# A change to a kernel

A Trainium2 kernel in raw Bass. Each change is traced through the code before it is run; then its result is given, and at the end why.

## The inputs

From the reference program:

~~~python
D_MODEL = 1024
BATCH = 1
SEQ = 512
DEPTH = 1
DEC_BATCH = 8
DEC_SEQ = 8
PAST_LEN = 2048
PAGE_SIZE = 128
ATT_WIDTH = D_MODEL // 2
SSM_WIDTH = D_MODEL - ATT_WIDTH
HEAD_DIM = 64
N_HEADS = ATT_WIDTH // HEAD_DIM
BRANCHES = ((128, 1), (512, 4), (2048, 16))
MAX_WINDOW = 2048
BLK = 128
SSM_GROUP = 16
N_SSM_GROUPS = SSM_WIDTH // SSM_GROUP
SSM_STATE = 64
DT_MIN = 0.001
DT_MAX = 0.1
PEER_HEADS = 8
N_KEYS = 128
N_EXPERTS = N_KEYS * N_KEYS
PEER_TOPK = 16
D_KEY = 256
PEER_BLOCK = 128
PLE_DIM = 256
ALPHA = (2 * DEPTH) ** 0.25
BETA = (8 * DEPTH) ** -0.25
LN_EPS = 1e-5
kernel_name = "hybrid_s5_dilated_peer_decoder_step"
~~~

The reference program's inputs, by name, type and shape:

~~~text
x_prompt: float32 [1, 512, 1024]
x_sample: float32 [8, 8, 1024]
cache_k: float32 [1, 8, 2048, 8, 64]
cache_v: float32 [1, 8, 2048, 8, 64]
state_ssm_re: float32 [1, 8, 32, 64]
state_ssm_im: float32 [1, 8, 32, 64]
p_prompt: float32 [1, 1, 512, 256]
p_sample: float32 [1, 8, 8, 256]
w_in: float32 [1, 1024, 2048]
b_in: float32 [1, 2048]
lam_re: float32 [1, 32, 64]
lam_im: float32 [1, 32, 64]
log_dt: float32 [1, 32]
ssm_b_re: float32 [1, 32, 64, 16]
ssm_b_im: float32 [1, 32, 64, 16]
ssm_c_re: float32 [1, 32, 16, 64]
ssm_c_im: float32 [1, 32, 16, 64]
ssm_d: float32 [1, 32, 16]
w_glu: float32 [1, 512, 512]
b_glu: float32 [1, 512]
g_att_out: float32 [1, 512]
g_ssm_out: float32 [1, 512]
w_out: float32 [1, 1024, 1024]
b_out: float32 [1, 1024]
ln1_g: float32 [1, 1024]
ln1_b: float32 [1, 1024]
w_pq: float32 [1, 1024, 2048]
sub_keys1: float32 [1, 128, 128]
sub_keys2: float32 [1, 128, 128]
peer_u: float32 [1, 16384, 1024]
peer_v: float32 [1, 16384, 1024]
w_ple: float32 [1, 256, 1024]
w_ple_gate: float32 [1, 1024, 1024]
ln2_g: float32 [1, 1024]
ln2_b: float32 [1, 1024]
~~~

## The kernel

This version passes the check below. Parts that the changes do not touch are left out, as marked.

~~~python
from contextlib import ExitStack
import numpy as np
import concourse.bass as bass
from concourse import mybir
F32 = mybir.dt.float32
U32 = mybir.dt.uint32
ALU = mybir.AluOpType
ACT = mybir.ActivationFunctionType
AX = mybir.AxisListType
P = 128
D = 1024
DC = D // P
AW = 512
CT = AW // P
NH, HD = 8, 64
SEQ, NB, NT = 512, 8, 8
ST = NB * NT
TOK = SEQ + ST
QB = SEQ // P
BLOCKS = QB + 1
PAST = 2048
BRANCHES = ((128, 1), (512, 4), (2048, 16))
NG, GC, NS = 32, 16, 64
SJ = NG * NS // P
COLD = (PAST - 512) // 2
NK = COLD + 512
KT = NK // P
SK = NK + ST
PLE = 256
PH, PK = 8, 16
EXP = PH * PK
NKEY = 128
ALPHA = 2.0 ** 0.25
EPS = 1e-5
RING = 8
HALF = RING // 2
PAIR = 2
TG = 32
SG = P // TG
STEPS = QB * EXP + EXP // 2
TWO_PI = 2.0 * np.pi
TP_HI = 6.28125
TP_LO = TWO_PI - TP_HI
FIRST_BANKS = 1024
WIDE = TOK // 2
ROUND = 1.5 * 2.0 ** 23
NEG = -3.0e38
def column(i, at, n):
    return slice(i * RING + at, i * RING + at + n) if isinstance(i, int) else bass.ds(i * RING + at, n)
def block_of(half_turn):
    return half_turn * HALF // EXP
def token_groups(h):
    b, at = divmod(h, 2 * EXP // RING)
    if b == QB:
        return [at] * HALF if at < 2 else [0, 1, 0, 1]
    if at in (0, 1, 30, 31):
        g = 2 * (at % 2)
        return [g, g, g + 1, g + 1]
    return list(range(SG))
def spreads(b, x):
    return b < QB or x == 0
def spread_count(b):
    return 8 * b if b < BLOCKS else 8 * QB + 4
def turns(engine, h0, h1, half_turn):
    if h0 % 2 and h0 < h1:
        half_turn(h0 // 2, 1)
        h0 += 1
    if h1 - h0 >= 4:
        with engine.Fori(h0 // 2, h1 // 2) as i:
            for x in range(2):
                half_turn(i, x)
        h0 = h1 // 2 * 2
    for h in range(h0, h1):
        half_turn(h // 2, h % 2)
def tokens_of(b):
    return b * P, (P if b < QB else ST)
def k_turn(b):
    return 2 * b - (b > 0)
def v_turn(b):
    return 2 * b + 2 - (b == NB - 1)
CACHE_TURNS = sorted([("k", b) for b in range(NB)] + [("v", b) for b in range(NB)],
                     key=lambda x: k_turn(x[1]) if x[0] == "k" else v_turn(x[1]))
PART_SLOT = [3, 0, 1, 2]
OUT_BANK = [0, 4, 4, 0, 4]
GLU_BEFORE = {NB - 3: 0, NB - 2: 2}
GLU_AFTER = {NB - 3: 1, NB - 2: 3}
SSM_OUT_AT = NB - 4
# ... lines 88 to 92 left out
    def experts(halves):
        nonlocal turn
        end = turn + halves
        while turn < end:
            at = turn % block
            upto = min(end, turn - at + next(x for x in (2, block - 2, block - 1, block) if x > at))
            order.append(("experts", turn, upto))
            turn = upto
# ... lines 101 to 121 left out
    def gate(b):
        experts(1)
        order.append(("gate_turn", b))
        experts(2)
        for half in range(2):
            order.append(("gate", b, half))
            experts(1)
            order.append(("gate_out", b, half))
            experts(2 if b < 2 else 3)
# ... lines 131 to 139 left out
ORDER = order_of_work()
def build(nc, A):
    ctx = ExitStack()
    with ctx:
        def sb(name, shape, dt=F32):
            return ctx.enter_context(nc.sbuf_tensor(name, shape, dt))
        def sem(name):
            return ctx.enter_context(nc.semaphore(name))
        W = sb("W", [P, 4, 4096])
        R = sb("R", [P, 16384])
        E = sb("E", [P, 19456])
        Wf = W[:, :, :].rearrange("p a b -> p (a b)")
        def view(base, at, *dims):
            n = int(np.prod(dims))
            v = base[:, at:at + n]
            if len(dims) == 2:
                v = v.rearrange("p (a b) -> p a b", a=dims[0])
            if len(dims) == 3:
                v = v.rearrange("p (a b c) -> p a b c", a=dims[0], b=dims[1])
            return v
# ... lines 160 to 170 left out
        small = sb("small", [P, 16])
        xT = view(E, 0, DC, TOK)
        mixT = xT
        qT = view(E, 4608, CT, TOK)
        kT = view(E, 6912, CT, TOK)
        uT = view(E, 9216, CT, TOK)
        vS = view(E, 11520, BLOCKS, AW)
        zT = view(E, 14080, CT, TOK)
        Craw = view(E, 17408, SJ, 2, 32)
        Csc = view(E, 18432, SJ, 2, 32)
# ... lines 181 to 209 left out
        keysT = view(E, 19040, 2, NKEY)
        pbias = view(R, 0, NH, SEQ)
        tc = view(R, 5120, SJ, P)
        ts = view(R, 7168, SJ, P)
        tm = view(R, 9216, SJ, P)
        wt = [view(R, 11264 + 1024 * i, 1024) for i in range(4)]
        rr = [view(R, 11264 + 512 * i, 4, P) for i in range(6)]
        turned = [[view(R, 14336 + 512 * c, 4, P) for c in range(4)],
                  [view(Wf, 8960 + 512 * c, 4, P) for c in range(4)]]
        Cneg = view(Wf, 11008, SJ, 32)
# ... lines 220 to 233 left out
        oS = view(Wf, 4096, P)
        sq = view(Wf, 8960, CT, TOK)
        sg = [view(Wf, 11264, TOK), view(R, 15360, TOK)]
        Bt = Wf[:, 3 * 4096:4 * 4096].rearrange("p (j x n) -> p j x n", j=SJ, x=2)
        glu = view(Wf, 3 * 4096, CT, 512)
        ple = view(Wf, 2 * 4096, 2, D)
        pT = view(Wf, 2 * 4096 + 2048, 2, TOK)
        sgm = view(Wf, 2 * 4096 + 3200, 512)
        gp = view(Wf, 3 * 4096, 2, D)
# ... lines 243 to 246 left out
        bank = ctx.enter_context(nc.psum_tensor("bank", [P, 8, 512], F32))
        bankf = bank[:, :, :].rearrange("p a b -> p (a b)")
        in_x = [sem("in_x0"), sem("in_x1")]
        in_lam, in_cols, in_const, in_ssm, in_pb, in_vrow = (
            sem(n) for n in ("in_lam", "in_cols", "in_const", "in_ssm", "in_pb", "in_vrow"))
        in_w = [sem(f"in_w{i}") for i in range(4)]
        in_Bt, in_sb, in_glu = sem("in_Bt"), sem("in_sb"), sem("in_glu")
        in_cache = [sem(f"in_cache{i}") for i in range(3)]
        in_w_first = sem("in_w_first")
        in_rows1, in_xr = sem("in_rows1"), sem("in_xr")
        in_out = [sem(f"in_out{i}") for i in range(2)]
        in_gate, in_rows2, in_keys, in_fold = sem("in_gate"), sem("in_rows2"), sem("in_keys"), sem("in_fold")
        in_pq = [sem(f"in_pq{i}") for i in range(4)]
        ysem, outs, kv_left = sem("ysem"), sem("outs"), sem("kv_left")
        os_zero, so_copied, so_turned = sem("os_zero"), sem("so_copied"), sem("so_turned")
        proj_full = sem("proj_full")
        q_done, k_done, v_done, u_done = (sem(n) for n in ("q_done", "k_done", "v_done", "u_done"))
        dve_chain, act_chain, pool_chain = sem("dve_chain"), sem("act_chain"), sem("pool_chain")
        trig_arg, trig_done, exp_done = sem("trig_arg"), sem("trig_done"), sem("exp_done")
        ssm_exp_in = sem("ssm_exp_in")
        tables_done = sem("tables_done")
        sc_full, sc_biased, p_ready, p_turned, pt_ready, o_full, o_normed, inverted = (
            sem(n) for n in ("sc_full", "sc_biased", "p_ready", "p_turned", "pt_ready", "o_full", "o_normed",
                             "inverted"))
        at_full, at_done = sem("at_full"), sem("at_done")
        bu_full, bu_used, hs_ready, y_full, y_used = (
            sem(n) for n in ("bu_full", "bu_used", "hs_ready", "y_full", "y_used"))
        ones_set, qblk_zero, qblk_set = sem("ones_set"), sem("qblk_zero"), sem("qblk_set")
        sbu_full, sbu_used, sx_ready, sy_full, sy_used = (
            sem(n) for n in ("sbu_full", "sbu_used", "sx_ready", "sy_full", "sy_used"))
        ss_full, ss_biased, sp_exp, sp_ready, sp_turned, spt_ready, so_full, so_used = (
            sem(n) for n in ("ss_full", "ss_biased", "sp_exp", "sp_ready", "sp_turned", "spt_ready", "so_full", "so_used"))
        z_ready, glu_full, sig_ready, mixed, sq_full, ssq_ready, rms_root = (
            sem(n) for n in ("z_ready", "glu_full", "sig_ready", "mixed", "sq_full", "ssq_ready", "rms_root"))
        out_full, out_used, var_ready, ln_root, h_ready = (
            sem(n) for n in ("out_full", "out_used", "var_ready", "ln_root", "h_ready"))
        ht_full, ht_ready, gate_full, gate_sig, gate_used = (
            sem(n) for n in ("ht_full", "ht_ready", "gate_full", "gate_sig", "gate_used"))
        cneg_set, ss_first, carried = sem("cneg_set"), sem("ss_first"), sem("carried")
        alpha_set, asc_ready = sem("alpha_set"), sem("asc_ready")
        pq_full, pq_ready, s_full, s_ready, s_used = (
            sem(n) for n in ("pq_full", "pq_ready", "s_full", "s_ready", "s_used"))
        gx_ready, gexp_done, picked, laid = (sem(n) for n in ("gx_ready", "gexp_done", "picked", "laid"))
        spread_full, hrep_ready = sem("spread_full"), sem("hrep_ready")
        staged, granted, slot_free, dotted, gelued, weighed, diagonal = (
            sem(n) for n in ("staged", "granted", "slot_free", "dotted", "gelued", "weighed", "diagonal"))
        landed = [sem(f"landed{r}") for r in range(RING)]
        y_var, y_root, y_made = sem("y_var"), sem("y_root"), sem("y_made")
        acc_used = sem("acc_used")
        PROJ = ([("q", c) for c in range(CT)] + [("k", c) for c in range(CT)]
                + [("v", b) for b in range(BLOCKS)] + [("u", c) for c in range(CT)])
        UNITS = [(qb, h) for qb in range(QB) for h in range(NH)]
        block = ctx.enter_context(nc.Block())
        @block.sync
        def _(sp):
            def load(dst, src, s):
                sp.dma_start(dst, src).then_inc(s, 16)
            def columns(w, c0, c1):
                return w.rearrange("p (c n) -> p c n", c=DC)[:, :, c0:c1]
# ... lines 306 to 320 left out
            sp.wait_ge(proj_full, CT)
            load(Bt, A["Bt"], in_Bt)
            sp.wait_ge(v_done, BLOCKS)
            for b in range(BLOCKS):
# ... lines 325 to 331 left out
            for n, (kind, b) in enumerate(CACHE_TURNS):
                if n == 1:
                    sp.wait_ge(y_used, 4 * QB)
                    sp.wait_ge(carried, 4 * QB)
                if n >= 3:
# ... lines 337 to 381 left out
            sp.wait_ge(outs, 16 * 3)
        @block.gpsimd
        def _(pool):
            n_link = [0]
            def link(ins):
                n_link[0] += 1
                ins.then_inc(pool_chain, 1)
                pool.wait_ge(pool_chain, n_link[0])
            tt = nc.gpsimd.tensor_tensor
            nc.gpsimd.memset(ones[:, :], 1.0).then_inc(ones_set, 1)
            pool.wait_ge(proj_full, len(PROJ))
            nc.gpsimd.memset(qblk.rearrange("p a b c -> p (a b c)"), 0.0).then_inc(qblk_zero, 1)
            def wide(k, n):
                return sm[:, k, :].unsqueeze(2).broadcast_to([P, SJ, n])
            for n in range(4 * QB):
                b, q = divmod(n, 4)
                j = slice(4 * q, 4 * q + 4)
                k, o = (0, 16) if b < QB - 1 else (10, 14)
                p_rc, p_is, p_rs, p_ic = (x[:, :, P - 1] for x in turned[n % 2])
                hl, hi = sm[:, 7, j], sm[:, 8, j]
                pool.wait_ge(hs_ready, n + 1)
                tt(hl, p_rc, p_is, ALU.subtract)
                link(tt(hi, p_rs, p_ic, ALU.add))
                tt(sm[:, 18, j], hl, sm[:, k, j], ALU.mult)
                tt(sm[:, 19, j], hi, sm[:, k + 1, j], ALU.mult)
                tt(sm[:, 12, j], hl, sm[:, k + 1, j], ALU.mult)
                link(tt(sm[:, 13, j], hi, sm[:, k, j], ALU.mult))
                tt(sm[:, o, j], sm[:, 18, j], sm[:, 19, j], ALU.subtract)
                tt(sm[:, o + 1, j], sm[:, 12, j], sm[:, 13, j], ALU.add).then_inc(carried, 1)
            pool.wait_ge(at_done, QB)
            nc.gpsimd.memset(oS, 0.0).then_inc(os_zero, 1)
            pool.wait_ge(tables_done, 1)
            pool.wait_ge(sbu_used, 2)
            link(tt(poolt1, xs[0], wide(10, ST), ALU.mult))
            link(tt(poolt2, xs[1], wide(11, ST), ALU.mult))
            link(tt(poolt1, poolt1, poolt2, ALU.subtract))
            link(tt(poolt2, xs[1], wide(10, ST), ALU.mult))
            link(tt(xs[1], xs[0], wide(11, ST), ALU.mult))
            link(tt(xs[1], xs[1], poolt2, ALU.add))
            link(nc.gpsimd.tensor_copy(xs[0], poolt1))
            vr, vi = (x.rearrange("p j (b t) -> p j b t", t=NT) for x in xs)
            u1, u2 = (x.rearrange("p j (a b) -> p a j b", b=NB) for x in (poolt1, poolt2))
            for t in range(NT):
# ... lines 425 to 435 left out
            nc.gpsimd.tensor_copy(xs_last[1], vi[:, :, :, NT - 1]).then_inc(sx_ready, 1)
            pool.wait_ge(out_full, BLOCKS)
            with pool.Fori(0, STEPS // RING) as i:
                for half in range(2):
                    pool.wait_ge(staged, 2 * i + half + 1)
                    for s in range(HALF):
                        r = half * HALF + s
                        pool.wait_ge(slot_free, i * RING + (r + 1))
                        pool.sem_inc(granted, 1)
                        pool.indirect_dma_start(
                            ring[r], None, A["uv"],
                            bass.IndirectOffsetOnAxis(ap=stage[:, half, s:s + 1], axis=0),
                        ).then_inc(landed[r], 16)
        @block.tensor
        def _(pe):
            mm = nc.tensor.matmul
            def wait_used(n):
                kind, c = PROJ[n]
                pe.wait_ge({"q": q_done, "k": k_done, "v": v_done, "u": u_done}[kind], c + 1)
            for n, (kind, c) in enumerate(PROJ):
# ... lines 456 to 466 left out
                if kind == "v":
                    t0, m = tokens_of(c)
                    for k in range(DC):
                        last = mm(a[0:m], xT[:, k, t0:t0 + m], w[:, k, :], start=(k == 0), stop=(k == DC - 1))
                else:
                    for x in range(2):
                        if n == 0:
                            pe.wait_ge(in_x[x], 16)
                        for k in range(DC):
                            last = mm(bank[:, 2 * (n % 2) + x, 0:WIDE], w[:, k, c * P:c * P + P],
                                      xT[:, k, x * WIDE:(x + 1) * WIDE], start=(k == 0), stop=(k == DC - 1))
                last.then_inc(proj_full, 1)
            def scores(i):
                qb, h = UNITS[i]
                p0, c = 64 * (h % 2), h // 2
                if i >= 2:
                    pe.wait_ge(sc_biased, i - 1)
                mm(bank[:, i % 2, 0:P * (qb + 1)], qT[p0:p0 + 64, c, qb * P:qb * P + P],
                   kT[p0:p0 + 64, c, 0:P * (qb + 1)], start=True, stop=True).then_inc(sc_full, 1)
            def turn_probs(i):
                qb, _ = UNITS[i]
                pe.wait_ge(p_ready, i + 1)
                if i >= 2:
                    pe.wait_ge(pt_ready, i - 1)
                for k in range(qb + 1):
                    last = nc.tensor.transpose(bank[:, 2 + i % 2, k * P:k * P + P],
                                               pbuf[:, i % 2, k * P:k * P + P], ident[:, :])
                last.then_inc(p_turned, 1)
            def values(i):
                qb, h = UNITS[i]
                pe.wait_ge(pt_ready, i + 1)
                if i >= 1:
                    pe.wait_ge(o_normed, i)
                o = bank[:, 4, 0:HD]
                for k in range(qb + 1):
                    last = mm(o, ptS[:, i % 2, k * P:k * P + P], vS[:, k, h * HD:h * HD + HD],
                              start=(k == 0), stop=(k == qb))
                last.then_inc(o_full, 1)
            def turn_att(qb):
                pe.wait_ge(o_normed, NH * (qb + 1))
                pe.wait_ge(y_used, 4 * (qb + 1))
                for c in range(CT):
                    last = nc.tensor.transpose(bank[:, 5, c * P:c * P + P],
                                               atok[:, qb % 2, c * P:c * P + P], ident[:, :])
                last.then_inc(at_full, 1)
            def ssm_in(n):
                b, q = divmod(n, 4)
                if n >= 1:
                    pe.wait_ge(bu_used, n)
                for x in range(2):
                    for j in range(4):
                        last = mm(bank[:, 6 + x, j * P:j * P + P], Bt[:, 4 * q + j, x, :],
                                  uT[:, q, b * P:b * P + P], start=True, stop=True)
                last.then_inc(bu_full, 1)
            def ssm_out(n):
                q = n % 4
                pe.wait_ge(hs_ready, n + 1)
                if n >= 1:
                    pe.wait_ge(y_used, n)
                if n >= 4 and n % 4 == 0:
                    pe.wait_ge(at_done, n // 4)
                for j in range(4):
                    t = 4 * q + j
                    for x, c in enumerate((Csc[:, t, 0, :], Cneg[:, t, :], Csc[:, t, 1, :], Csc[:, t, 1, :])):
                        last = mm(bank[32 * j:32 * j + 32, 5, 0:P], c, turned[n % 2][x][:, j, :],
                                  start=(x == 0), stop=(x == 3), skip_group_check=True)
                last.then_inc(y_full, 1)
            pe.wait_ge(q_done, CT)
            pe.wait_ge(k_done, CT)
            pe.wait_ge(v_done, BLOCKS)
            pe.wait_ge(u_done, CT)
            pe.wait_ge(in_const, 16 * 2)
            pe.wait_ge(in_Bt, 16)
            pe.wait_ge(cneg_set, 1)
            scores(0)
            ssm_in(0)
            for i in range(len(UNITS) + 3):
                if i + 1 < len(UNITS):
                    scores(i + 1)
                if i < len(UNITS):
                    turn_probs(i)
                if 1 <= i <= len(UNITS):
                    values(i - 1)
                if i % 2 == 1 and i // 2 + 1 < 4 * QB:
                    ssm_in(i // 2 + 1)
                if i % 2 == 1 and 1 <= i // 2 <= 4 * QB:
                    ssm_out(i // 2 - 1)
                if i > 2 and (i - 2) % NH == 0:
                    turn_att((i - 2) // NH - 1)
            def s_ssm_in(x):
                if x == 0:
                    pe.wait_ge(y_used, 4 * QB)
                else:
                    pe.wait_ge(sbu_used, 1)
                for j in range(SJ):
                    last = mm(bankf[:, 6 * 512 + j * ST:6 * 512 + (j + 1) * ST], Bt[:, j, x, :],
                              uT[:, j // 4, SEQ:TOK], start=True, stop=True)
                last.then_inc(sbu_full, 1)
            def s_scores(b):
                n = k_turn(b)
                keys = kcS[n % 3]
                pe.wait_ge(in_cache[n % 3], 16 * (n // 3 + 1))
                if b >= 1:
                    pe.wait_ge(ss_biased, b)
                for n0 in range(0, NK, 512):
                    n1 = min(n0 + 512, NK)
                    for c in range(CT):
                        last = mm(bankf[0:ST, n0:n1], qblk[:, b, c, :], keys[:, c, n0:n1],
                                  start=(c == 0), stop=(c == CT - 1))
                    if n1 == FIRST_BANKS:
                        last.then_inc(ss_first, 1)
                for c in range(CT):
                    last = mm(bankf[0:ST, NK:SK], qblk[:, b, c, :], kT[:, c, SEQ:TOK],
                              start=(c == 0), stop=(c == CT - 1))
                last.then_inc(ss_full, 1)
            def s_turn(b):
                pe.wait_ge(sp_ready, b + 1)
                if b >= 1:
                    pe.wait_ge(spt_ready, b)
                for k in range(KT + 1):
                    m = P if k < KT else ST
                    last = nc.tensor.transpose(bankf[0:m, 3 * 512 + k * ST:3 * 512 + (k + 1) * ST],
                                               pbuf[0:ST, b % 2, k * P:k * P + m], ident[0:ST, 0:ST])
                last.then_inc(sp_turned, 1)
            def s_values(b):
# ... lines 592 to 597 left out
                for k in range(KT + 1):
                    for c in range(CT):
                        o = bank[32 * c:32 * c + 16, 5, 0:P]
                        pt = ptS[:, b % 2, k * ST + 16 * c:k * ST + 16 * c + 16]
                        if k < KT:
                            mm(o, pt, rows[:, k, c * P:c * P + P], start=(k == 0), stop=False, skip_group_check=True)
                        else:
                            last = mm(o, pt[0:ST], vS[0:ST, QB, c * P:c * P + P], start=False, stop=True,
                                      skip_group_check=True)
                last.then_inc(so_full, 1)
            def s_turn_out(b):
                pe.wait_ge(so_copied, b + 1)
                nc.tensor.transpose(bank[:, 5, P:2 * P], oS, ident[:, :]).then_inc(so_turned, 1)
            def s_ssm_out():
                pe.wait_ge(sx_ready, 1)
                pe.wait_ge(sbu_used, 2)
                for j in range(SJ):
                    p0 = 32 * (j % 4)
                    for x in range(2):
                        last = mm(bank[p0:p0 + 32, 6, (j // 4) * ST:(j // 4 + 1) * ST], Craw[:, j, x, :],
                                  xs[x][:, j, :], start=(x == 0), stop=(x == 1), skip_group_check=True)
                last.then_inc(sy_full, 1)
            def glu_tile(c):
                if c == 0:
                    pe.wait_ge(in_glu, 16)
                    pe.wait_ge(z_ready, 1)
                else:
                    pe.wait_ge(sig_ready, c)
                for x in range(2):
                    for k in range(CT):
                        last = mm(bank[:, 6 + x, 0:WIDE], glu[:, k, c * P:c * P + P],
                                  zT[:, k, x * WIDE:(x + 1) * WIDE], start=(k == 0), stop=(k == CT - 1))
                last.then_inc(glu_full, 1)
# ... lines 631 to 652 left out
            for b in range(BLOCKS):
                t0, m = tokens_of(b)
                for c in range(CT):
                    mm(bank[0:m, 7, b:b + 1], sq[:, c, t0:t0 + m], ones[:, 0:1], start=(c == 0), stop=(c == CT - 1))
            def project(b):
                t0, m = tokens_of(b)
                for half in range(2):
                    if b == 0:
                        pe.wait_ge(in_out[half], 16)
                    for part in range(2):
                        for k in range(CT):
                            last = mm(bank[0:m, OUT_BANK[b] + 2 * part + half, :],
                                      mixT[:, CT * part + k, t0:t0 + m], wout[half][:, CT * part + k, :],
                                      start=(k == 0), stop=(k == CT - 1))
                last.then_inc(out_full, 1)
            def turn_h(b, n):
                _, m = tokens_of(b)
                pe.wait_ge(h_ready, b + 1)
                if n >= 1:
                    pe.wait_ge(ht_ready, n)
                if 1 <= n <= BLOCKS:
                    pe.wait_ge(pq_ready, 4 * n)
                    pe.wait_ge(s_ready, 4 * n)
                for c in range(DC):
                    last = nc.tensor.transpose(bank[:, c // 4, (c % 4) * P:(c % 4) * P + m],
                                               hS[0:m, b, c * P:c * P + P], ident[0:m, 0:m])
                last.then_inc(ht_full, 1)
            def gate_turn(b):
                if b == 0:
                    pe.wait_ge(in_gate, 16 * 4)
                else:
                    pe.wait_ge(gate_used, 2 * b)
                turn_h(b, BLOCKS + b)
            def gate(b, half):
                t0, m = tokens_of(b)
                pe.wait_ge(ht_ready, BLOCKS + b + 1)
                to = 2 - 2 * half
                for k in range(2):
                    mm(bank[0:m, to + 1, :], pT[:, k, t0:t0 + m], ple[:, k, half * 512:half * 512 + 512],
                       start=(k == 0), stop=(k == 1))
                w = W[:, half, :].rearrange("p (c n) -> p c n", c=DC)
                for k in range(DC):
                    last = mm(bank[0:m, to, :], hT[:, k, 0:m], w[:, k, :], start=(k == 0), stop=(k == DC - 1))
                last.then_inc(gate_full, 1)
            def turn(b):
                turn_h(b, b)
            def ask(b, c):
# ... lines 700 to 708 left out
                for j in range(4):
                    for k in range(DC):
                        last = mm(bank[:, (2, 0)[c % 2], j * P:j * P + m], w[:, k, j * P:j * P + P],
                                  hT[:, k, 0:m], start=(k == 0), stop=(k == DC - 1))
                last.then_inc(pq_full, 1)
            def match(b, c):
                _, m = tokens_of(b)
                n = 4 * b + c
                pe.wait_ge(pq_ready, n + 1)
                if n >= 2:
                    pe.wait_ge(s_ready, n - 1)
                for j in range(4):
                    last = mm(bank[0:m, (3, 1)[c % 2], j * P:j * P + P], qpT[:, c % 2, j * P:j * P + m],
                              keysT[:, j % 2, :], start=True, stop=True)
                last.then_inc(s_full, 1)
            def spread_h(b, x):
# ... lines 725 to 729 left out
                for n in range(4 * x, 4 * x + 4):
# ... lines 731 to 733 left out
                    mm(bank[:, 4 + 2 * (b % 2) + half, :], fold[TG * j:TG * j + TG, :],
                       hS[TG * j:TG * j + TG, b, half * 512:half * 512 + 512], start=True, stop=True).then_inc(
                           spread_full, 1)
            def experts(h0, h1):
# ... lines 738 to 745 left out
                def half_turn(i, x):
                    js = token_groups(2 * i + x if isinstance(i, int) else h0)
                    for s in range(HALF):
                        r = HALF * x + s
                        p0 = TG * js[s]
                        pe.wait_ge(diagonal, i * RING + (r + 1))
                        for half in range(2):
                            last = mm(acc[p0:p0 + TG, half * 512:half * 512 + 512], wsel[:, r, :],
                                      ring[r][:, D + half * 512:D + half * 512 + 512],
                                      start=False, stop=True, skip_group_check=True)
                        last.then_inc(slot_free, 1)
# ... lines 757 to 799 left out
        def _(act):
            f = nc.scalar.activation
            n_link = [0]
            def link(ins):
                n_link[0] += 1
                ins.then_inc(act_chain, 1)
                act.wait_ge(act_chain, n_link[0])
# ... lines 807 to 827 left out
            def exps(i):
                qb, _ = UNITS[i]
                n = P * (qb + 1)
                act.wait_ge(sc_biased, i + 1)
                f(pbuf[:, i % 2, 0:n], pbuf[:, i % 2, 0:n], ACT.Exp, bias=small[:, i % 2:i % 2 + 1],
                  accum_out=small[:, 4 + i % 4:5 + i % 4]).then_inc(p_ready, 1)
            def copy_pt(i):
                qb, _ = UNITS[i]
                n = P * (qb + 1)
                act.wait_ge(p_turned, i + 1)
                if i >= 2:
                    act.wait_ge(o_full, i - 1)
                nc.scalar.copy(ptS[:, i % 2, 0:n], bank[:, 2 + i % 2, 0:n]).then_inc(pt_ready, 1)
            def norm_out(i):
                qb, h = UNITS[i]
                act.wait_ge(o_full, i + 1)
                act.wait_ge(inverted, i + 1)
                if h == 0 and qb >= 2:
                    act.wait_ge(at_done, qb - 1)
                f(atok[:, qb % 2, h * HD:h * HD + HD], bank[:, 4, 0:HD], ACT.Copy,
                  scale=small[:, 12 + i % 4:13 + i % 4]).then_inc(o_normed, 1)
            def att_out(qb):
                act.wait_ge(o_normed, NH * (qb + 1))
                link(f(asc.rearrange("p a b -> p (a b)"), atok[:, qb % 2, 0:CT * ST], ACT.Square,
                       accum_out=small[:, 8 + 2 * (qb % 2):9 + 2 * (qb % 2)]))
                f(asc.rearrange("p a b -> p (a b)"), atok[:, qb % 2, CT * ST:AW], ACT.Square,
                  accum_out=small[:, 9 + 2 * (qb % 2):10 + 2 * (qb % 2)])
                act.wait_ge(at_full, qb + 1)
                for c in range(CT):
                    last = f(mixT[:, c, qb * P:qb * P + P], bank[:, 5, c * P:c * P + P], ACT.Copy,
                             scale=cols[:, 16 + c:17 + c])
                last.then_inc(at_done, 1)
# ... lines 860 to 869 left out
            def copy_ssm_in(x):
                act.wait_ge(sbu_full, x + 1)
                nc.scalar.copy(xs[x].rearrange("p a b -> p (a b)"), bankf[:, 6 * 512:8 * 512]).then_inc(sbu_used, 1)
            def s_exp(b):
                act.wait_ge(ss_biased, b + 1)
                f(pbuf[0:ST, b % 2, :], pbuf[0:ST, b % 2, :], ACT.Exp, bias=small[0:ST, b % 2:b % 2 + 1],
                  accum_out=small[0:ST, 4 + b % 2:5 + b % 2]).then_inc(sp_exp, 1)
            def s_copy(b):
                act.wait_ge(sp_turned, b + 1)
                if b >= 2:
                    act.wait_ge(so_full, b - 1)
                nc.scalar.copy(ptS[:, b % 2, 0:KT * ST], bankf[:, 3 * 512:3 * 512 + KT * ST])
                nc.scalar.copy(ptS[0:ST, b % 2, KT * ST:(KT + 1) * ST],
                               bankf[0:ST, 3 * 512 + KT * ST:3 * 512 + (KT + 1) * ST]).then_inc(spt_ready, 1)
            def s_copy_out(b):
                act.wait_ge(so_full, b + 1)
                if b == 0:
                    act.wait_ge(os_zero, 1)
                else:
                    act.wait_ge(so_turned, b)
                for c in range(CT):
                    last = nc.scalar.copy(oS[32 * c:32 * c + 16], bank[32 * c:32 * c + 16, 5, 0:P])
                last.then_inc(so_copied, 1)
            def z_gelu():
                act.wait_ge(sy_used, 1)
                z = zT.rearrange("p a b -> p (a b)")
                f(z, z, ACT.Gelu_apprx_tanh).then_inc(z_ready, 1)
            def glu_gate(c):
                act.wait_ge(glu_full, c + 1)
                if c >= 2:
                    act.wait_ge(mixed, c - 1)
                f(sg[c % 2].rearrange("p (x t) -> p x t", x=2), bank[:, 6:8, 0:WIDE], ACT.Sigmoid,
                  bias=cols[:, 12 + c:13 + c]).then_inc(sig_ready, 1)
# ... lines 903 to 919 left out
            def copy_ht(b, n):
                _, m = tokens_of(b)
                act.wait_ge(ht_full, n + 1)
                if 1 <= n <= BLOCKS:
                    act.wait_ge(pq_full, 4 * n)
                elif n > BLOCKS:
                    act.wait_ge(gate_full, 2 * (n - BLOCKS))
                src = bank[:, 0:2, :].rearrange("p a (b t) -> p (a b) t", b=4)
                nc.scalar.copy(hT[:, :, 0:m], src[:, :, 0:m]).then_inc(ht_ready, 1)
            def gate_turn(b):
                copy_ht(b, BLOCKS + b)
            def gate_out(b, half):
                _, m = tokens_of(b)
                act.wait_ge(gate_full, 2 * b + half + 1)
                if 2 * b + half >= 1:
                    act.wait_ge(gate_used, 2 * b + half)
                f(sgm[0:m], bank[0:m, 2 - 2 * half, :], ACT.Sigmoid).then_inc(gate_sig, 1)
            def turn(b):
                copy_ht(b, b)
            def ask_out(b, c):
                _, m = tokens_of(b)
                n = 4 * b + c
                act.wait_ge(pq_full, n + 1)
                if n >= 2:
                    act.wait_ge(s_full, n - 1)
                src = bank[:, (2, 0)[c % 2], :].rearrange("p (a t) -> p a t", t=P)
                dst = qpT[:, c % 2, :].rearrange("p (a t) -> p a t", t=P)
                nc.scalar.copy(dst[:, :, 0:m], src[:, :, 0:m]).then_inc(pq_ready, 1)
            def match_out(b, c):
                _, m = tokens_of(b)
                n = 4 * b + c
                act.wait_ge(s_full, n + 1)
                if n >= 2:
                    act.wait_ge(s_used, n - 1)
                nc.scalar.copy(sS[0:m, c % 2, :, :].rearrange("p a b -> p (a b)"),
                               bank[0:m, (3, 1)[c % 2], :]).then_inc(s_ready, 1)
            def cross(b, c):
                _, m = tokens_of(b)
                act.wait_ge(gx_ready, 4 * b + c + 1)
                f(gx[0:m], gx[0:m], ACT.Exp).then_inc(gexp_done, 1)
            def copy_stage(half, at):
                return nc.scalar.copy(stage[:, half, :], egall[:, 0, at])
# ... lines 962 to 980 left out
            def spread_h(b, x):
                if b == 0:
                    act.wait_ge(in_fold, 16)
                for n in range(4 * x, 4 * x + 4):
                    j, half = divmod(n, 2)
                    act.wait_ge(spread_full, spread_count(b) + n + 1)
                    nc.scalar.copy(hrep[:, j, half * 512:half * 512 + 512],
                                   bank[:, 4 + 2 * (b % 2) + half, :]).then_inc(hrep_ready, 1)
# ... lines 989 to 1015 left out
            def ln_roots(b):
                act.wait_ge(var_ready, b + 1)
                f(rstd[:, b:b + 1], rstd[:, b:b + 1], ACT.Sqrt).then_inc(ln_root, 1)
# ... lines 1019 to 1028 left out
            for half in range(2):
                copy_stage(half, slice(half * HALF, half * HALF + HALF)).then_inc(staged, 1)
            for b in range(2, BLOCKS):
                ln_roots(b)
# ... lines 1033 to 1036 left out
            def finish(b):
                act.wait_ge(y_var, b + 1)
                f(lnrow[:, 2:3], lnrow[:, 1:2], ACT.Sqrt).then_inc(y_root, 1)
# ... lines 1040 to 1045 left out
        def _(dve):
# ... lines 1047 to 1050 left out
            def link(ins):
                n_link[0] += 1
                ins.then_inc(dve_chain, 1)
                dve.wait_ge(dve_chain, n_link[0])
            def mark(ins):
                n_link[0] += 1
                ins.then_inc(dve_chain, 1)
                return n_link[0]
            def after(n):
                dve.wait_ge(dve_chain, n)
# ... lines 1061 to 1088 left out
            def wide(k, n):
                return sm[:, k, :].unsqueeze(2).broadcast_to([P, SJ, n])
            def q_done_job(c):
                n = PROJ.index(("q", c))
                dve.wait_ge(proj_full, n + 1)
                tsc(qT[:, c, :].rearrange("p (x t) -> p x t", x=2), bank[:, 2 * (n % 2):2 * (n % 2) + 2, 0:WIDE],
                    cols[:, c:c + 1], HD ** -0.5, ALU.add, ALU.mult).then_inc(q_done, 1)
# ... lines 1096 to 1108 left out
            nc.vector.memset(tc[:, :, 0:1], 1.0)
            nc.vector.memset(ts[:, :, 0:1], 0.0)
            nc.vector.tensor_copy(sm[:, 12, :], sm[:, 8, :])
            nc.vector.tensor_copy(tm, wide(3, P))
            link(nc.vector.tensor_copy(sm[:, 13, :], sm[:, 7, :]))
            nc.vector.memset(tm[:, :, 0:1], 0.0)
            def v_done_job(b):
                _, m = tokens_of(b)
                n = PROJ.index(("v", b))
                dve.wait_ge(proj_full, n + 1)
                tt(vS[0:m, b, :], bank[0:m, 2 * (n % 2), :], vrow[0:m], ALU.add).then_inc(v_done, 1)
            dve.wait_ge(in_vrow, 16)
            n = 1
            while n < P:
                w = [x[:, 0:SJ * n].rearrange("p (a b) -> p a b", b=n) for x in wt]
                tt(w[0], tc[:, :, 0:n], wide(12, n), ALU.mult)
                tt(w[1], ts[:, :, 0:n], wide(13, n), ALU.mult)
                tt(w[2], tc[:, :, 0:n], wide(13, n), ALU.mult)
                link(tt(w[3], ts[:, :, 0:n], wide(12, n), ALU.mult))
                tt(tc[:, :, n:2 * n], w[0], w[1], ALU.subtract)
                tt(ts[:, :, n:2 * n], w[2], w[3], ALU.add)
                tt(sm[:, 18, :], sm[:, 12, :], sm[:, 12, :], ALU.mult)
                tt(sm[:, 19, :], sm[:, 13, :], sm[:, 13, :], ALU.mult)
# ... lines 1132 to 1140 left out
            def add_bias(i):
                qb, h = UNITS[i]
                m = P * (qb + 1)
                dve.wait_ge(sc_full, i + 1)
                if i >= 2:
                    dve.wait_ge(p_turned, i - 1)
                link(nc.vector.tensor_tensor_reduce(
                    pbuf[:, i % 2, 0:m], bank[:, i % 2, 0:m], pbias[:, h, SEQ - m:SEQ], 1.0, NEG,
                    ALU.add, ALU.max, small[:, 2 + i % 2:3 + i % 2]))
                tsc(small[:, i % 2:i % 2 + 1], small[:, 2 + i % 2:3 + i % 2], -1.0, None, ALU.mult).then_inc(sc_biased, 1)
            def invert(i):
                dve.wait_ge(p_ready, i + 1)
                nc.vector.reciprocal(small[:, 12 + i % 4:13 + i % 4], small[:, 4 + i % 4:5 + i % 4]).then_inc(
                    inverted, 1)
            def keep_squares(qb):
                dve.wait_ge(at_done, qb + 1)
                tt(ssq[:, 0, qb:qb + 1], small[:, 8 + 2 * (qb % 2):9 + 2 * (qb % 2)],
                   small[:, 9 + 2 * (qb % 2):10 + 2 * (qb % 2)], ALU.add)
            def flat(x):
                return x.rearrange("p a b -> p (a b)")
            def scan(n):
                b, q = divmod(n, 4)
                j = slice(4 * q, 4 * q + 4)
                c_, s_ = tc[:, j, :], ts[:, j, :]
                re = bank[:, 6, :].rearrange("p (a t) -> p a t", t=P)
                im = bank[:, 7, :].rearrange("p (a t) -> p a t", t=P)
                r_re, r_im, t1, t2, t3, t4 = rr
                p_rc, p_is, p_rs, p_ic = turned[n % 2]
                dve.wait_ge(bu_full, n + 1)
                tt(t1, re, c_, ALU.mult)
                m12 = mark(tt(t2, im, s_, ALU.mult))
                tt(t3, im, c_, ALU.mult)
                tt(t4, re, s_, ALU.mult).then_inc(bu_used, 1)
                after(m12)
                m_re = mark(tt(r_re, t1, t2, ALU.add))
                dve.wait_ge(bu_used, n + 1)
                m_im = mark(tt(r_im, t3, t4, ALU.subtract))
                if b > 0:
                    dve.wait_ge(carried, n - 3)
                    after(m_re)
                    m_re = mark(tt(r_re[:, :, 0], r_re[:, :, 0], sm[:, 16, j], ALU.add))
                    after(m_im)
                    m_im = mark(tt(r_im[:, :, 0], r_im[:, :, 0], sm[:, 17, j], ALU.add))
                m = flat(tm[:, j, :])
                after(m_re)
                m_re = mark(nc.vector.tensor_tensor_scan(flat(t1), m, flat(r_re), 0.0, ALU.mult, ALU.add))
                after(m_im)
                m_im = mark(nc.vector.tensor_tensor_scan(flat(t2), m, flat(r_im), 0.0, ALU.mult, ALU.add))
                if n >= 2:
                    dve.wait_ge(y_full, n - 1)
                    dve.wait_ge(carried, n - 1)
                after(m_re)
                tt(p_rc, t1, c_, ALU.mult)
                tt(p_rs, t1, s_, ALU.mult)
                after(m_im)
                tt(p_is, t2, s_, ALU.mult)
                tt(p_ic, t2, c_, ALU.mult).then_inc(hs_ready, 1)
            def skip_term(n):
                b, q = divmod(n, 4)
                dve.wait_ge(y_full, n + 1)
                stt(zT[:, q, b * P:b * P + P], uT[:, q, b * P:b * P + P], cols[:, 24 + q:25 + q],
                    bank[:, 5, 0:P], ALU.mult, ALU.add).then_inc(y_used, 1)
            dve.wait_ge(in_pb, 16)
            dve.wait_ge(u_done, CT)
            tsc(Cneg, Csc[:, :, 0, :], -1.0, None, ALU.mult).then_inc(cneg_set, 1)
            for i in range(len(UNITS) + 4):
                if i < len(UNITS):
                    add_bias(i)
                if 1 <= i <= len(UNITS):
                    invert(i - 1)
                if i % 2 == 1 and i // 2 >= 2:
                    skip_term(i // 2 - 2)
                if i % 2 == 1 and i // 2 < 4 * QB:
                    scan(i // 2)
                if 4 <= i <= len(UNITS) and (i - 3) % NH == 0:
                    keep_squares((i - 3) // NH - 1)
            keep_squares(QB - 1)
            nc.vector.tensor_copy(sm[:, 9, :], sm[:, 0, :]).then_inc(hs_ready, 1)
            def s_bias(b):
                dve.wait_ge(ss_first, b + 1)
                if b >= 2:
                    dve.wait_ge(sp_turned, b - 1)
                nc.vector.tensor_tensor_reduce(
                    pbuf[0:ST, b % 2, 0:FIRST_BANKS], bankf[0:ST, 0:FIRST_BANKS], sbias[0:ST, 0:FIRST_BANKS],
                    1.0, NEG, ALU.add, ALU.max, small[0:ST, 8:9])
                dve.wait_ge(ss_full, b + 1)
                nc.vector.tensor_tensor_reduce(
                    pbuf[0:ST, b % 2, FIRST_BANKS:NK], bankf[0:ST, FIRST_BANKS:NK], sbias[0:ST, FIRST_BANKS:NK],
                    1.0, NEG, ALU.add, ALU.max, small[0:ST, 10:11])
                link(nc.vector.tensor_tensor_reduce(
                    pbuf[0:ST, b % 2, NK:SK], bankf[0:ST, NK:SK], sbias[0:ST, NK + b * ST:NK + (b + 1) * ST], 1.0, NEG,
                    ALU.add, ALU.max, small[0:ST, 9:10]))
                link(nc.vector.tensor_reduce(small[0:ST, 8:9], small[0:ST, 8:11], AX.X, ALU.max))
                tsc(small[0:ST, b % 2:b % 2 + 1], small[0:ST, 8:9], -1.0, None, ALU.mult).then_inc(ss_biased, 1)
            def s_norm(b):
                dve.wait_ge(sp_exp, b + 1)
                link(nc.vector.reciprocal(small[0:ST, 12:13], small[0:ST, 4 + b % 2:5 + b % 2]))
                tsc(pbuf[0:ST, b % 2, :], pbuf[0:ST, b % 2, :], small[0:ST, 12:13], None, ALU.mult).then_inc(sp_ready, 1)
            def s_out(b):
                dve.wait_ge(so_turned, b + 1)
                for e in range(2):
                    src = bank[64 * e:64 * e + 64, 5, P:2 * P].rearrange("p (c g) -> p c g", c=CT)
                    last = nc.vector.tensor_copy(
                        mixT[64 * e:64 * e + 64, 0:CT, SEQ + b * NT:SEQ + (b + 1) * NT],
                        src[:, :, e * NT:(e + 1) * NT])
                last.then_inc(so_used, 1)
            def s_skip_term():
                dve.wait_ge(sy_full, 1)
                for q in range(CT):
                    last = stt(zT[:, q, SEQ:TOK], uT[:, q, SEQ:TOK], cols[:, 24 + q:25 + q],
                               bank[:, 6, q * ST:(q + 1) * ST], ALU.mult, ALU.add)
                last.then_inc(sy_used, 1)
            def glu_product(c):
                dve.wait_ge(sig_ready, c + 1)
                link(tt(sg[c % 2], sg[c % 2], zT[:, c, :], ALU.mult))
                tt(sq[:, c, :], sg[c % 2], sg[c % 2], ALU.mult)
                tsc(mixT[:, CT + c, :], sg[c % 2], cols[:, 20 + c:21 + c], None, ALU.mult).then_inc(mixed, 1)
            dve.wait_ge(in_sb, 16)
            dve.wait_ge(hs_ready, 4 * QB + 1)
            s_bias(0)
            s_norm(0)
# ... lines 1262 to 1274 left out
            dve.wait_ge(so_used, NB)
            tt(asc, mixT[:, 0:CT, SEQ:TOK], mixT[:, 0:CT, SEQ:TOK], ALU.mult).then_inc(asc_ready, 1)
            dve.wait_ge(asc_ready, 1)
            for c in range(CT):
                last = tsc(mixT[:, c, SEQ:TOK], mixT[:, c, SEQ:TOK], cols[:, 16 + c:17 + c], None, ALU.mult)
            last.then_inc(mixed, 1)
            dve.wait_ge(sq_full, 1)
# ... lines 1282 to 1287 left out
            def best16(v, i, x, m):
                link(nc.vector.max(v[:, 0:8], x))
                nc.vector.max_index(i[:, 0:8], v[:, 0:8], x)
                link(nc.vector.match_replace(sw[0:m, 0:x.shape[1]], v[:, 0:8], x, NEG))
                link(nc.vector.max(v[:, 8:16], sw[0:m, 0:x.shape[1]]))
                return nc.vector.max_index(i[:, 8:16], v[:, 8:16], sw[0:m, 0:x.shape[1]])
            def tops(b, c, half):
                _, m = tokens_of(b)
                n = 4 * b + c
                if half == 0:
                    dve.wait_ge(s_ready, n + 1)
                for j in range(2 * half, 2 * half + 2):
                    last = best16(tv[0:m, j, :], ti[0:m, j, :], sS[0:m, c % 2, j, :], m)
                    if j < 3:
                        link(last)
                if half == 1:
                    last.then_inc(s_used, 1)
            def cross(b, c):
                _, m = tokens_of(b)
                n = 4 * b + c
                dve.wait_ge(s_used, n + 1)
                for e in range(2):
                    a = tv[0:m, 2 * e, :].unsqueeze(2).broadcast_to([m, PK, PK])
                    d = tv[0:m, 2 * e + 1, :].unsqueeze(1).broadcast_to([m, PK, PK])
                    link(tt(cand[0:m, e, :].rearrange("p (a b) -> p a b", b=PK), a, d, ALU.add))
                    link(best16(sc[0:m, e, :], ci[0:m, e, :], cand[0:m, e, :], m))
                tt(gx[0:m], sc[0:m], sc[0:m, :, 0:1].broadcast_to([m, 2, PK]), ALU.subtract).then_inc(gx_ready, 1)
# ... lines 1315 to 1339 left out
            def residual(b):
# ... lines 1341 to 1343 left out
                o = OUT_BANK[b] * 512
                link(stt(hS[0:m, b, :], bankf[0:m, o:o + D], ssq[0:m, 0, b:b + 1], hS[0:m, b, :], ALU.mult, ALU.add))
                stt(hS[0:m, b, :], bankf[0:m, o + D:o + 2 * D], ssq[0:m, 1, b:b + 1], hS[0:m, b, :],
                    ALU.mult, ALU.add).then_inc(out_used, 1)
                dve.wait_ge(out_used, b + 1)
# ... lines 1349 to 1353 left out
            def normal(b):
                _, m = tokens_of(b)
                dve.wait_ge(ln_root, b + 1)
                link(nc.vector.reciprocal(rstd[0:m, b:b + 1], rstd[0:m, b:b + 1]))
                link(tsc(hS[0:m, b, :], hS[0:m, b, :], mv[0:m, b, 0:1], rstd[0:m, b:b + 1], ALU.subtract, ALU.mult))
                link(tt(hS[0:m, b, :], hS[0:m, b, :], rows1[0:m, 1, :], ALU.mult))
                tt(hS[0:m, b, :], hS[0:m, b, :], rows1[0:m, 2, :], ALU.add).then_inc(h_ready, 1)
# ... lines 1361 to 1374 left out
                def half_turn(i, x):
                    js = token_groups(2 * i + x if isinstance(i, int) else h0)
                    if isinstance(i, int) and (2 * i + x) * HALF in (b * EXP, b * EXP + HALF):
                        dve.wait_ge(hrep_ready, spread_count(b) + 4 * (js[0] // 2) + 4)
                    for s in range(HALF):
                        r = x * HALF + s
                        dve.wait_ge(landed[r], 16 * i + 16)
                        last = nc.vector.tensor_tensor_reduce(
                            ring[r][:, 0:D], ring[r][:, 0:D], hrep[:, js[s], :], 1.0, 0.0, ALU.mult, ALU.add,
                            dots[:, x, s:s + 1])
                        if s % PAIR == PAIR - 1:
                            last.then_inc(dotted, 1)
                turns(dve, h0, h1, half_turn)
            def gate_out(b, half):
                _, m = tokens_of(b)
                dve.wait_ge(gate_sig, 2 * b + half + 1)
                tt(gp[0:m, b % 2, half * 512:half * 512 + 512], sgm[0:m], bank[0:m, 3 - 2 * half, :],
                   ALU.mult).then_inc(gate_used, 1)
            def sum_of(b):
                _, m = tokens_of(b)
                dve.wait_ge(slot_free, RING + (EXP * (b + 1) if b < QB else STEPS))
                return bankf[0:m, (4 + 2 * (b % 2)) * 512:(6 + 2 * (b % 2)) * 512]
            def put_by(b):
                nc.vector.tensor_copy(keep, sum_of(b)).then_inc(acc_used, 1)
                dve.wait_ge(acc_used, b + 1)
# ... lines 1400 to 1426 left out
def multiplicity(d):
    return sum(((d >= 0) & (d <= w) & (d % s == 0)).astype(np.float64) for w, s in BRANCHES)
def bias_of(d, slope):
    m = multiplicity(d)
    return np.where(m > 0, -slope * d + np.log(np.maximum(m, 1)), -1.0e30).astype(np.float32)
def tiles(w, parts):
    k, n = w.shape
    return np.ascontiguousarray(w.reshape(k // P, P, parts, n // parts).transpose(2, 1, 0, 3).reshape(parts, P, -1))
def by_channel(v):
    return v.reshape(-1, P).T
def spread(v):
    return np.broadcast_to(v, (P,) + v.shape)
def cache_order():
    r = np.arange(PAST)
    old = r < PAST - 512
    return np.concatenate([r[old & (r % 16 < NT)], r[~old], r[old & (r % 16 >= NT)]])
def layouts(i):
# ... lines 1444 to 1462 left out
    def states(v):
        return v.reshape(SJ, P).T
# ... lines 1465 to 1497 left out
    a["fold"] = np.tile(np.eye(TG, dtype=np.float32), (SG, SG))
    a["iota"] = spread(np.arange(PK, dtype=np.float32))
    return {k: np.ascontiguousarray(v) for k, v in a.items()}
def kernel(**inputs):
# ... lines 1502 to 1505 left out
    A = {n: nc.dram_tensor("d_" + n, v.shape, mybir.dt.from_np(v.dtype), kind="ExternalInput").ap() for n, v in arrays.items()}
    made = {"y": (TOK, D), "k_out": (P, CT, TOK), "v_out": (TOK, AW), "stp_out": (P, 2, SJ), "sts_out": (P, 2, SJ, NB)}
    for n, shape in made.items():
        A[n] = nc.dram_tensor("d_" + n, shape, F32, kind="ExternalOutput").ap()
# ... lines 1510 to 1522 left out
~~~

## The check

Each version is built for the chip and then run in the instruction-level simulator with its race detector on. The run must end, and the outputs must be finite and agree with the reference within bounds. A version can fail by a data race, a semaphore race, a deadlock, NaN or inf, wrong values, a read of memory that it has not written, or a refusal by the build. The simulator fills memory that was never written with NaN and refuses most reads of bytes that still belong to an earlier tile.

## Change 1, to the kernel above

~~~diff
--- before.py
+++ after.py
@@ -515,8 +515,9 @@
                     pe.wait_ge(bu_used, n)
                 for x in range(2):
                     for j in range(4):
-                        last = mm(bank[:, 6 + x, j * P:j * P + P], Bt[:, 4 * q + j, x, :],
-                                  uT[:, q, b * P:b * P + P], start=True, stop=True)
+                        r = slice(32 * j, 32 * j + 32)
+                        last = mm(bank[:, 6 + x, j * P:j * P + P], Bt[r, 4 * q + j, x, :],
+                                  uT[r, q, b * P:b * P + P], start=True, stop=True)
                 last.then_inc(bu_full, 1)
             def ssm_out(n):
                 q = n % 4
@@ -559,8 +560,9 @@
                 else:
                     pe.wait_ge(sbu_used, 1)
                 for j in range(SJ):
-                    last = mm(bankf[:, 6 * 512 + j * ST:6 * 512 + (j + 1) * ST], Bt[:, j, x, :],
-                              uT[:, j // 4, SEQ:TOK], start=True, stop=True)
+                    r = slice(32 * (j % 4), 32 * (j % 4) + 32)
+                    last = mm(bankf[:, 6 * 512 + j * ST:6 * 512 + (j + 1) * ST], Bt[r, j, x, :],
+                              uT[r, j // 4, SEQ:TOK], start=True, stop=True)
                 last.then_inc(sbu_full, 1)
             def s_scores(b):
                 n = k_turn(b)
~~~

### Trace

1. The diff has two hunks.
   - Hunk one, `ssm_in(n)`: the operands `Bt[:, 4 * q + j, x, :]` and `uT[:, q, ...]` become rows `32*j` to `32*j+32`. The outputs in banks 6 and 7, the flags and `bu_full` are unchanged.
   - Hunk two, `s_ssm_in(x)`: the same cut, with rows `32 * (j % 4)`. The outputs are 64 columns each across banks 6 and 7, and `sbu_full` is unchanged.

2. Is each operand legal? `Bt[r, ...]` is [32, 128] and `uT[r, ...]` is [32, 128] or [32, 64]. Both start at partition 0, 32, 64 or 96, and the two starts agree. The output is 128 partitions from 0 and at most 128 columns of fp32. `spread_h` already uses `fold[TG * j:TG * j + TG, :]` with 32 rows as stationary operand. This closes as legal.

3. Does a 32-row contraction keep the sum? There are `NG * NS / P` = 16 state tiles, so one tile holds 128 states, which is 2 groups of 64. Two groups are 2*16 = 32 channels. Tile t therefore belongs to channels 32t to 32t+31, which is channel tile t//4, rows 32*(t%4).
   - With t = 4q+j this gives rows 32j of `uT[:, q]`, exactly the slice.
   - For t = 5: q = 1, j = 1, rows 32 to 63. For t = 15: q = 3, rows 96 to 127.
   - `ssm_out` agrees, since it sends tile 4q+j to `bank[32 * j:32 * j + 32, 5, 0:P]`.
   - The filling of `Bt` in `layouts` is left out. By this structure the dropped rows should be zero, and no printed line contradicts that.

4. Are the data written before the read? `pe.wait_ge(in_Bt, 16)` and `pe.wait_ge(u_done, CT)` stand before `ssm_in(0)`. The slices read a subset of the old bytes, so those waits cover them.

5. Do the accumulate flags still work? Each matmul is its own group with `start=True, stop=True`. A later start clears bits in the bank, not data, and nothing accumulates onto the earlier columns. Values are safe from the flags.

6. What about the engines around the PE? For n = 0 the matmuls fill banks 6 and 7, then `bu_full` reaches 1 and `scan(0)` reads. For n = 1 the PE waits for `bu_used` 1, and for n = 15 for 15. In `s_ssm_in`, x = 0 waits for `y_used` 16 and x = 1 for `sbu_used` 1. Cross-engine order is unchanged.

7. Are the matmuls within one call still ordered against each other in PSUM? Before, all used 128 rows, thus the same row groups. Now `ssm_in(0)`, x = 0, issues:
   - j = 0: rows 0 to 31, bank 6, columns 0 to 127;
   - j = 1: rows 32 to 63, bank 6, columns 128 to 255;
   - j = 2: rows 64 to 95, columns 256 to 383;
   - j = 3: rows 96 to 127, columns 384 to 511.

   No wait stands between them. The Trainium skill's TensorE page says matmuls in distinct row groups run concurrently, starting about 4 ns apart. Its PSUM page says different row tiles may not access one bank at the same time, that software must synchronise them, and that writes from different row tiles of one tiling mode into one bank × quadrant raise a collision. All four cover all four quadrants of bank 6. Starting and completing in program order does not help, because the writes overlap in time.

8. Does another trip avoid it? For x = 1 the four go to bank 7 in the same way. At n = 8 and n = 15 the one `bu_used` wait precedes all eight matmuls. In `s_ssm_in`, j = 0 to 7 share bank 6 and j = 8 to 15 share bank 7, cycling rows 0, 32, 64, 96 with no wait. The hazard is on every call.

9. Do the older narrow contractions share it? `scores(i)` uses 64 rows at 0 or 64, but with `bank[:, i % 2, ...]` heads of opposite parity land in different banks. `spread_h` does return to a bank with another row tile; the lines before its matmul are left out, so its ordering is not shown. Neither settles the new code, which rotates row tiles inside one bank.

10. Weighing: legality, channel mapping, inputs and semaphore counts hold, so no hang or refusal is expected. The first fault met is in `ssm_in(0)`: unordered writes of different row tiles into bank 6. The forecast is a PSUM bank conflict reported as a data race. The remaining doubt is whether the detector models PE row tiles as concurrent; if it does not, the values should agree.

Verdict before the run: it fails with a data race (chance of passing: 36 in 100).

### Result

The version failed with a data race.

~~~text
PsumBankConflict: PSUM bank conflict (core 0): PE WRITE(bank) and the earlier PE WRITE(bank) both use PSUM bank 6, partitions 0-31, and nothing orders them: the earlier instruction is PE instruction #234 and engine PE is only synchronized with PE instructions through #232. PSUM collision: two Tensor Engine matmuls from different row tiles (stationary operands at SBUF partitions 0 and 32, tiling mode 32x128) write the same PSUM bank quadrant (partitions 0-127 and 0-127) without ordering. The PE array runs different row tiles of one tiling mode concurrently; on trn2 this is NRT error 1004 (PSUM_COLLISION) at 4 or more fp32 columns per matmul and silently wrong sums at 1-2 columns.
Prior Instruction I-785 :  PE Matmult out=[dt.float32@bank_set+3072:[[4096, 128], [1, 128]]] in=[dt.float32@E_set+9216:[[19456, 32], [1, 128]], dt.float32@W_set+12288:[[16384, 32], [1, 128]]] start_tensor_calc=True stop_tensor_calc=True tile_size=(32, 128) tile_position=(0, 0) 
Current Instruction I-786 :  PE Matmult out=[dt.float32@bank_set+3200:[[4096, 128], [1, 128]]] in=[dt.float32@E_set+631808:[[19456, 32], [1, 128]], dt.float32@W_set+536832:[[16384, 32], [1, 128]]] start_tensor_calc=True stop_tensor_calc=True tile_size=(32, 128) tile_position=(32, 0) 
~~~

## Trying a fix

Step 7 found it: I-785 and I-786 are the `j = 0` and `j = 1` matmuls of `ssm_in(0)`, row tiles (0, 0) and (32, 0), both writing bank 6. A repair can order each change of row tile, in `s_ssm_in` too.

~~~diff
--- before.py
+++ after.py
@@ -263,4 +263,5 @@
         q_done, k_done, v_done, u_done = (sem(n) for n in ("q_done", "k_done", "v_done", "u_done"))
         dve_chain, act_chain, pool_chain = sem("dve_chain"), sem("act_chain"), sem("pool_chain")
+        row_chain = sem("row_chain")
         trig_arg, trig_done, exp_done = sem("trig_arg"), sem("trig_done"), sem("exp_done")
         ssm_exp_in = sem("ssm_exp_in")
@@ -510,13 +511,20 @@
                                                atok[:, qb % 2, c * P:c * P + P], ident[:, :])
                 last.then_inc(at_full, 1)
+            n_row = [0]
+            def row_link(ins):
+                n_row[0] += 1
+                ins.then_inc(row_chain, 1)
+                pe.wait_ge(row_chain, n_row[0])
             def ssm_in(n):
                 b, q = divmod(n, 4)
                 if n >= 1:
                     pe.wait_ge(bu_used, n)
-                for x in range(2):
-                    for j in range(4):
-                        r = slice(32 * j, 32 * j + 32)
+                for j in range(4):
+                    r = slice(32 * j, 32 * j + 32)
+                    for x in range(2):
                         last = mm(bank[:, 6 + x, j * P:j * P + P], Bt[r, 4 * q + j, x, :],
                                   uT[r, q, b * P:b * P + P], start=True, stop=True)
+                    if j < 3:
+                        row_link(last)
                 last.then_inc(bu_full, 1)
             def ssm_out(n):
@@ -560,8 +568,11 @@
                 else:
                     pe.wait_ge(sbu_used, 1)
-                for j in range(SJ):
-                    r = slice(32 * (j % 4), 32 * (j % 4) + 32)
-                    last = mm(bankf[:, 6 * 512 + j * ST:6 * 512 + (j + 1) * ST], Bt[r, j, x, :],
-                              uT[r, j // 4, SEQ:TOK], start=True, stop=True)
+                for g in range(4):
+                    r = slice(32 * g, 32 * g + 32)
+                    for j in range(g, SJ, 4):
+                        last = mm(bankf[:, 6 * 512 + j * ST:6 * 512 + (j + 1) * ST], Bt[r, j, x, :],
+                                  uT[r, j // 4, SEQ:TOK], start=True, stop=True)
+                    if g < 3:
+                        row_link(last)
                 last.then_inc(sbu_full, 1)
             def s_scores(b):
~~~

Each row tile now completes in banks 6 and 7 before the next starts; existing `bu_used`, `y_used` and `sbu_used` waits order successive calls. `row_chain` reaches 16*3 + 2*3 = 54, every increment being waited for before the next, so no deadlock or semaphore race is expected. The final matmul still signals `bu_full` or `sbu_full`. The main remaining risk is a nonzero dropped row of `Bt`, whose filling is left out; the channel mapping makes that unlikely. Chance of passing: 88 in 100.

The patched version passed the check.

The pass shows that the narrow contraction gives values within the check's bounds and that neither a deadlock nor a semaphore race appears; the patched version was not run on a chip. The patch cures the fault and keeps the 32-row slices. It gives up the overlap of different row tiles, between banks 6 and 7 as well. No run tested the `s_ssm_in` hunk alone, so the need for its waits rests on the code.

## Why change 1 failed

The deciding rule is in the message and on the Trainium skill's PSUM page: different row tiles may not access one bank at the same time, and software must order them. Before the change every matmul of `ssm_in` and `s_ssm_in` read all 128 rows, so all of them used one row tile and queue order was enough.

A chip would be harmed: with 128 columns per matmul, the PSUM page gives error 1004.

The trace in hindsight. The forecast was right, and step 7 decided it. The result settles step 10's doubt whether the detector treats row tiles as concurrent. Step 8's claim about `s_ssm_in` follows from the code, but no run reached the unordered form of that function. Step 3 rested in part on left-out lines of `layouts`, and the failing run ended before any values were compared. The patched version keeps the slices and agrees with the reference within bounds, which supports that step's channel mapping. Step 9 left `spread_h` open because the lines before its matmul are left out. A chance of 36 was too generous once step 7 had found the pattern and step 8 had found it on every call.

To carry over. When a change narrows a matmul's contraction to row slices at rotating start partitions, check that matmuls from different row tiles of one tiling mode do not write one PSUM bank and quadrant without a wait or an explicit drain between them, even at disjoint columns.
